# A change to a kernel

A Trainium2 kernel in raw Bass. Each change is traced through the code before it is run; then its result is given, and at the end why.

## The inputs

From the reference program:

~~~python
D_MODEL = 1024
BATCH = 1
SEQ = 512
DEPTH = 2
N_MIXERS = 2
N_META = 16
N_HEADS = 8
HEAD_DIM = D_MODEL // (2 * N_HEADS)
V_DIM = 2 * HEAD_DIM
CONV_WIDTH = 3
CONV_GROUPS = 8
D_FF = 4 * D_MODEL
Q_BLOCK = 128
RMS_EPS = 1e-6
N_ATTN_LAYERS = (DEPTH + 1) // 2
N_CONV_LAYERS = DEPTH // 2
DEPTH_2 = 1
CHUNK = 64
D_MIX = D_MODEL
D_POOL = D_MIX // 2
POOL_WINDOWS = (2, 4, 8, 16)
N_POOL_GROUPS = len(POOL_WINDOWS)
POOL_GROUP = D_POOL // N_POOL_GROUPS
D_RWKV = D_MIX - D_POOL
RWKV_HEAD = 64
N_RWKV_HEADS = D_RWKV // RWKV_HEAD
DECAY_LORA = 64
AAA_LORA = 64
D_SHIFT = 3 * D_RWKV + DECAY_LORA + AAA_LORA
D_IN = 2 * D_POOL + D_SHIFT + D_RWKV
NORM_EPS = 1e-6
GN_EPS = 64e-5
_drawn_inputs = setup_inputs
def setup_inputs(seed=0):
    out = dict(first_inputs(seed))
    for name, value in second_inputs(seed + 1).items():
        if name != "x":
            out[name + "_2"] = value
    return out
def setup_inputs(seed=0):
    import zlib
    import numpy as np
    out = dict(_drawn_inputs(seed))
    spreads = {}
    factors = {'pool_scale_2': 7.931,
     'a0_2': 6.386,
     'k_k_2': 21.71,
     'k_a_2': 3.415,
     'gn_gain_2': 6.109,
     'gn_bias_2': 28.195}
    for name, (base, spread) in spreads.items():
        noise = np.random.default_rng([zlib.crc32(name.encode()), seed]).standard_normal(out[name].shape)
        drawn = base * np.exp(spread * noise) if base else spread * noise
        out[name] = __import__('jax').numpy.asarray(drawn.astype(out[name].dtype))
    for name, factor in factors.items():
        out[name] = (out[name] * factor).astype(out[name].dtype)
    return out
~~~

## The kernel

This version passes the check below. Parts that the changes do not touch are left out, as marked.

~~~python
from contextlib import ExitStack
import math
import numpy as np
import concourse.bass as bass
from concourse import mybir
F32 = mybir.dt.float32
F32R = mybir.dt.float32r
ACT = mybir.ActivationFunctionType
ALU = mybir.AluOpType
P = 128
D = 1024
KT = D // P
META, SEQ = 16, 512
TOK = META + SEQ
# ... lines 15 to 23 left out
SPLIT = META + SEQ // 2
BANK = 512
# ... lines 26 to 29 left out
V_A0, V_KK, V_KA, V_RK, V_GG, V_GB, V_FG = (V_W0 + 4 * i for i in range(1, 8))
V_END = V_FG + 8
C_IDENT, C_ONES, C_DIST = 0, P, 2 * P
C_BLK = C_DIST + TOK
C_MDL, C_MR, C_ME, C_MD = C_BLK + P, C_BLK + 2 * P, C_BLK + 2 * P + 64, C_BLK + 3 * P
C_RESET = C_MD + 64
C_PFIX = C_RESET + SEQ
C_END = C_PFIX + 4 * 16
HD = 64
CH = 64
SUB = 16
NCH = SEQ // CH
PAIRS = 4
GN_EPS = 64e-5
DECAY = math.exp(-0.5)
POOL_W = (2, 4, 8, 16)
PAD = 16
OPEN = 6
LEAD = 4
O2_TILES = [(o, k) for o in range(LEAD) for k in range(KT - 2)] + [(o, KT - 2) for o in range(LEAD)]
O2_TILES += [(o, k) for o in range(LEAD, OPEN + 1) for k in range(KT - 1)] + [(o, KT - 1) for o in range(OPEN + 1)]
O2_TILES += [(KT - 1, k) for k in range(KT)]
O2_EARLY = OPEN * (KT - 1)
def where(cols):
    a, b = cols
    off = BANK - SPLIT
    return [(a, SPLIT, a + off, BANK), (SPLIT, b, BANK, b + off)], slice(a + off, b + off)
def part(cols, half=None):
    return where(cols)[0] if half is None else [where(cols)[0][half]]
# ... lines 59 to 64 left out
def block_slice(cols):
    p = block_part(cols)
    return slice(p[0][2], p[-1][3])
def tokens(cols, half=None, off=0):
    p = part(cols, half)
    return slice(p[0][0] - off, p[-1][1] - off)
# ... lines 71 to 92 left out
def program(nc, xT, vecs, consts, mats, weights, out):
    NBLK = weights.shape[0]
    with ExitStack() as whole:
# ... lines 96 to 101 left out
        con = sb("con", [P, C_END])
# ... lines 103 to 105 left out
        sq = sb("sq", [P, 2, TOK])
        acc = sb("acc", [P, TOK])
        rms = sb("rms", [P, TOK])
        rstd = sb("rstd", [P, 2, TOK])
        t1 = sb("t1", [P, 2, TOK])
        eps_t = sb("eps_t", [P, 2])
# ... lines 112 to 139 left out
        with ExitStack() as mlp:
            ah.append(sb("ah1", [P, KT, NW], F32R, mlp))
            al.append(sb("al1", [P, KT, NW], F32R, mlp))
# ... lines 143 to 146 left out
        with ExitStack() as tri:
            def mats_of(name, *shape):
                return sb(name, [P, *(shape or (NCH, CH))], F32, tri)
# ... lines 150 to 157 left out
        x2h = sb("x2h", [P, KT, SEQ], F32R, second)
        x2l = sb("x2l", [P, KT, SEQ], F32R, second)
        sg, av, cs, Gp, Gt, Gi, k2 = (sb(n, [P, SEQ], F32, second) for n in ("sg", "av", "cs", "Gp", "Gt", "Gi", "k2"))
        kn, tw = acc[:, 0:SEQ], con[0:HD, C_DIST:C_DIST + SEQ]
        z = sb("z", [P, 13, 1 + SEQ], F32, second)
        zu = sb("zu", [P, 4, PAD + SEQ], F32, second)
        gate = sb("gate", [P, 8, SEQ], F32, second)
        BK = sb("BK", [P, PAIRS, NCH, 2, CH], F32, second)
        bonus = sb("bonus", [P, PAIRS, SEQ], F32, second)
        g_end = sb("g_end", [P, PAIRS, NCH], F32, second)
        Sg = sb("Sg", [P, CH], F32, second)
        ET, B8 = (b.rearrange("p (c t) -> p c t", t=CH) for b in (k2[:], z[:, 0, 1:]))
        second.close()
        sgs, avs = (sg[:], sq[:, 1, 0:SEQ]), (av[:], sq[:, 0, 0:SEQ])
# ... lines 172 to 177 stand in the diff
        PV = whole.enter_context(nc.psum_tensor("PV", [P, BANK], F32))
        vec2_loaded = sem("vec2_loaded"); dist_loaded = sem("dist_loaded"); odd_ready = sem("odd_ready")
        vec_loaded = sem("vec_loaded"); con_loaded = sem("con_loaded")
        con2_loaded = sem("con2_loaded"); mat_loaded = sem("mat_loaded")
        h_loaded = [sem(f"h_loaded{k}") for k in range(KT)]
        w_loaded = [sem(f"w_loaded{i}") for i in range(2)]
# ... lines 184 to 207 left out
        def S(name):
            if name not in sems:
                sems[name] = sem(name)
            return sems[name]
        def bank(n):
            return (G[0][:, 0:BANK], G[0][:, BANK:], G[1][:, 0:BANK], G[1][:, BANK:], ST[:, 0:BANK], ST[:, BANK:],
                    PO[:], PV[:])[n]
# ... lines 215 to 218 left out
        def col(v, p):
            return vec[:, v + p:v + p + 1]
        HALF = [slice(0, 4), slice(4, 8)]
        ROW = [slice(0, HD), slice(HD, P)]
        B_IN2, B_O2 = 192, 217
        ident = con[:, C_IDENT:C_IDENT + P]
        ones = con[:, C_ONES:C_ONES + P]
        def gain(layer, n, k):
            if layer == 2:
                return col(V_N2, k)
# ... lines 229 to 246 left out
        def squared_tile(c, j, s4):
            return sq[:, s4 % 2] if c == 0 and j in (2, 3) else t1[:, s4 % 2]
# ... lines 249 to 271 left out
            h = HEADS - 1 if s == TURNS - 1 else (s - 7) // 3
            return h if (s % 3 == 1 and 0 <= h < HEADS - 1) or s == TURNS - 1 else None
        Z_SLOT = [0] + [i + p for p in range(PAIRS) for i in (1, 5, 9)]
        def feature_step(j):
            p, i = divmod(j - 2, 5)
# ... lines 277 to 289 stand in the diff
            steps = [(system_, 0, *t) for t in START]
            for p in range(PAIRS):
# ... lines 292 to 298 stand in the diff
                            steps.append((system_, p + 1, *starts[word]))
                    else:
# ... lines 301 to 316 stand in the diff
        system_, tail_, mix_, out_ = range(4)
        STEPS, ENDS = woven()
        def alpha(p, x, c):
            return z[ROW[x], 1 + p, 1 + CH * c:1 + CH * c + CH]
        def rcv(p, x, c):
            return z[ROW[x], 5 + p, 1 + CH * c:1 + CH * c + CH]
        def state(p, c):
            return z[:, 9 + p, 1 + CH * c:1 + CH * c + CH]
        block = whole.enter_context(nc.Block())
        @block.sync
        def _(sp):
            def load_rows(k):
                sp.dma_start(hres[:, k], xT[k * P:(k + 1) * P, :]).then_inc(h_loaded[k], 16)
            def load_first(b):
                sp.dma_start(raw[:, b], weights[b]).then_inc(w_loaded[b], 16)
            sp.dma_start(vec[:, 0:V_SUBLN], vecs[:, 0:V_SUBLN]).then_inc(vec_loaded, 16)
            load_rows(0)
            load_first(0)
            sp.dma_start(con[:, 0:C_DIST], consts[:, 0:C_DIST]).then_inc(con_loaded, 16)
# ... lines 336 to 338 left out
            sp.dma_start(vec[:, V_SUBLN:], vecs[:, V_SUBLN:]).then_inc(vec2_loaded, 16)
            sp.dma_start(con[:, C_DIST:C_BLK], consts[:, C_DIST:C_BLK]).then_inc(dist_loaded, 16)
            sp.dma_start(con[:, C_BLK:], consts[:, C_BLK:]).then_inc(con2_loaded, 16)
            sp.dma_start(mat[:], mats).then_inc(mat_loaded, 16)
            def load(b, j, s):
                if isinstance(b, int) and b < 2:
                    return
                sp.wait_ge(lo_ready, b - 1)
                src = weights[b] if isinstance(b, int) else weights[bass.ds(b, 1)].rearrange("b p n -> p (b n)")
                sp.dma_start(raw[:, s % 2], src).then_inc(w_loaded[s % 2], 16)
            blocks(sp, 0, NBLK, load)
            for k in LAST_ORDER:
                if k in BESIDE:
                    sp.wait_ge(S("beside_ready"), BESIDE.index(k) + 1)
                else:
                    sp.wait_ge(S("out_ready"), ALONE.index(k) + 1)
                sp.dma_start(out[k * P:(k + 1) * P, :], hres[:, k, META:]).then_inc(stored, 16)
            sp.wait_ge(stored, 16 * KT)
        @block.gpsimd
        def _(pool):
# ... lines 359 to 373 left out
            pool.wait_ge(S("BK_ready"), 4 * PAIRS)
# ... lines 375 to 404 left out
        def _(act):
            def split(b, s):
                if isinstance(b, int):
                    if b >= NBLK:
                        return
                    act.wait_ge(w_loaded[s % 2], 16 * (b // 2 + 1))
                    if b >= 4:
                        act.wait_ge(block_done, b - 3)
                nc.scalar.activation(whi[:, s], raw[:, s % 2], ACT.Copy).then_inc(hi_ready, 1)
            def step(b0, n, evac=None):
                def body(b, j, s):
                    if isinstance(b, int):
                        split(b + HELD, s)
                    else:
# ... lines 419 to 421 left out
                        nc.scalar.activation(whi[:, s], raw[:, s % 2], ACT.Copy).then_inc(hi_ready, 1)
# ... lines 423 to 425 left out
            def stat_root(s, cols, half=None):
# ... lines 427 to 433 left out
                nc.scalar.activation(rms[:, tokens(cols, half)], ST[:, pieces[0][2]:pieces[-1][3]], ACT.Sqrt,
                                     scale=1.0 / D if s % 2 else 1.0 / (32 * D), bias=eps_t[:, 0:1])\
                    .then_inc(rms_ready, 1)
            def sums_copied(s, cols, half):
                act.wait_ge(sq_used, sq_base(s) + KT * (half + 1))
                (_, _, p0, p1), = part(cols, half)
                nc.scalar.activation(t1[:, half, 0:p1 - p0], ST[:, p0:p1], ACT.Copy).then_inc(sums_out, 1)
            def post_squares(b0, i, cols, layer, n):
# ... lines 442 to 450 left out
                def half_square_of(j, half):
# ... lines 452 to 459 left out
                    nc.scalar.activation(sq[:, j % 2, c], m[:, j, c], ACT.Square).then_inc(psq_ready, 1)
                def input_row(k, half):
                    if k < KT:
# ... lines 463 to 465 left out
                        nc.scalar.activation(hi, hres[:, k, c], ACT.Copy, scale=gain(layer, n, k)).then_inc(x_hi, 1)
# ... lines 467 to 526 left out
            for k in range(KT):
                act.wait_ge(h_loaded[k], 16)
                nc.scalar.activation(xh[:, k], hres[:, k], ACT.Copy, scale=gain(0, 0, k)).then_inc(x_hi, 1)
# ... lines 530 to 535 left out
            nc.scalar.activation(t1[:, 0], ST[:, where(ALL)[1]], ACT.Copy).then_inc(sums_out, 1)
# ... lines 537 to 541 left out
            def turned_weights(t):
# ... lines 543 to 550 left out
                nc.scalar.activation(aT[0:META, t % 2, 0, 0:rows], mb[0:META, m0:m0 + rows], ACT.Copy).then_inc(at_copied, 1)
# ... lines 552 to 564 left out
            def exponentials(n):
                rows, w = queries(n % 5)[1], span(n % 5)
                for c in range(2):
# ... lines 568 to 570 left out
                    nc.scalar.activation(prob[0:rows, n % 2, c, 0:w], negs[0:rows, n % 2, c, 0:w], ACT.Exp, scale=-1.0,
                                         bias=nmax[0:rows, c, n:n + 1], accum_out=den[0:rows, c, n:n + 1])\
                        .then_inc(prob_ready, 1)
            def head_high(h):
                act.wait_ge(ot_ready, h + 1)
                nc.scalar.activation(ah[0][:, h, :], ST[:, where(NEED)[1]], ACT.Copy, scale=gsub[:, 0:1]).then_inc(a_hi, 1)
# ... lines 577 to 581 left out
            for s in range(TURNS):
                prev, cur = tiles(s - 1), tiles(s)
                if cur and s % 3 == 0:
# ... lines 585 to 590 left out
                    nc.scalar.activation(vtok[0:META, h % 2, 0, :], G[1][0:META, 0:P], ACT.Copy).then_inc(v_copied, 1)
# ... lines 592 to 628 left out
            for j in range(KT):
# ... lines 630 to 633 left out
                nc.scalar.activation(ah[1][:, j, 0:SEQ], m[:, j, 2:2 + SEQ], ACT.Copy).then_inc(a_hi, 1)
            post_squares(B_CO, 2, OUT, 1, 2)
            mlp(1, OUT, 3, (2, 0))
            for j in range(25):
                split(B_IN2 + j + HELD, (B_IN2 + j) % 4)
                p, i = feature_step(j)
                if j == 1:
                    act.wait_ge(S("shifted"), 1)
                    nc.scalar.activation(tw[:], z[0:HD, 0, 1:], ACT.Tanh).then_inc(S("tanh_ready"), 1)
                if i == 0:
# ... lines 644 to 646 left out
                    nc.scalar.activation(sgs[p % 2], bank(4), ACT.Sigmoid, bias=col(V_W0, p)).then_inc(S("sg_ready"), 1)
                    act.wait_ge(S("aa_ready"), p + 1)
                    nc.scalar.activation(avs[p % 2], bank(5), ACT.Sigmoid, bias=col(V_A0, p)).then_inc(S("av_ready"), 1)
# ... lines 650 to 652 left out
                    nc.scalar.activation(kn[:], z[:, 1 + p, 1:], ACT.Square, scale=col(V_KK, p)).then_inc(S("ksq_ready"), 1)
                if i == 1:
                    act.wait_ge(S("knorm_sum"), p + 1)
                    nc.scalar.activation(kn[:], bank(6), ACT.Sqrt).then_inc(S("kn_ready"), 1)
                    act.wait_ge(S("cp_ready"), p + 1)
                    nc.scalar.activation(Gt[:], cs[:], ACT.Exp, scale=-DECAY).then_inc(S("Gt_ready"), 1)
                    nc.scalar.activation(Gi[:], cs[:], ACT.Exp, scale=DECAY).then_inc(S("Gi_ready"), 1)
                    nc.scalar.activation(Gp[:], Gp[:], ACT.Exp, scale=-DECAY).then_inc(S("Gp_ready"), 1)
                for n in {20: range(4), 21: (4,), 22: (5,), 23: (6,), 24: (7,)}.get(j, ()):
                    act.wait_ge(tile_out, B_IN2 + 18 + n)
                    nc.scalar.activation(gate[:, n], gate[:, n], ACT.Silu).then_inc(S("gate_ready"), 1)
            def copy_out(need, n, done, dst, src):
                act.wait_ge(S(need), n)
                nc.scalar.activation(dst, src, ACT.Copy).then_inc(S(done), 1)
            def system(p, name, g):
                n2 = 2 * p + g + 1
                if name == "turn":
                    act.wait_ge(S("rv_turned"), p + 1)
                    for x in range(2):
                        nc.scalar.activation(UV[p % 2][x][ROW[1 - x]], chunks(bank(0))[ROW[1 - x]], ACT.Copy)\
# ... lines 673 to 690 left out
                    copy_out("q_ready", p + 1, "q_out", BK[:, p, :, 0, :], chunks(bank(4)))
                elif name == "pt":
                    copy_out("pt_ready", p + 1, "pt_out", BK[:, p, :, 1, :], chunks(bank(5)))
            def tail(p, name, c):
                if name == "y":
                    copy_out("y_ready", p + 1, "yt_out", gn_y, bank(7))
# ... lines 697 to 705 stand in the diff
                    act.wait_ge(S("ya_ready"), k + 1)
                else:
                    act.wait_ge(S("yb_ready"), k - 3)
                src = zu[:, k, PAD:] if k < 4 else z[:, 1 + k, 1:]
                nc.scalar.activation(x2h[:, k, :], src, ACT.Copy).then_inc(x_hi, 1)
            for steps in (STEPS, ENDS):
                for kind, n, name, g in steps:
                    if kind == system_:
                        system(n, name, g)
                        if n == PAIRS - 1 and name in ("z2", "q", "pt"):
                            last_high({"z2": g, "q": 2, "pt": 3}[name])
                    elif kind == tail_:
                        tail(n, name, g)
# ... lines 719 to 725 stand in the diff
                        split(b, b % 4)
            last_high(KT - 1)
            for j in range(KT):
                act.wait_ge(tile_out, B_O2 + j + 1)
                if j >= 2:
                    act.wait_ge(psq_added, POST_ADD * 4 + j - 1)
                nc.scalar.activation(sq[:, j % 2, 0:SEQ], hres[:, j, META:], ACT.Square).then_inc(psq_ready, 1)
                if j - 1 in BESIDE:
                    nc.scalar.activation(hres[:, j - 1, META:], hres[:, j - 1, META:], ACT.Copy, scale=col(V_FG, j - 1))\
                        .then_inc(S("rstd_copied"), 1)
            act.wait_ge(post_sum, 9)
            nc.scalar.activation(rms[:, 0:4], G[0][:, 0:4], ACT.Sqrt, scale=1.0 / D, bias=eps_t[:, 0:1]).then_inc(rms_ready, 1)
            act.wait_ge(S("rstd_spread"), 2)
            nc.scalar.activation(t1[:, 0, 0:SEQ], G[1][:, 0:BANK], ACT.Copy).then_inc(S("rstd_copied"), 1)
        @block.vector
        def _(dve):
            def stat_recip(s, cols, half=None):
                c = tokens(cols, half)
                dve.wait_ge(rms_ready, stat_count(s, half))
                nc.vector.reciprocal(rstd[:, s % 2, c], rms[:, c]).then_inc(rstd_ready, 1)
# ... lines 746 to 752 left out
            def add_square(i, j, cols, half=None):
                c = tokens(cols, half, cols[0])
                dve.wait_ge(psq_ready, POST_SQ * i + half_square(j, half))
                if j == 0:
                    nc.vector.tensor_copy(acc[:, c], sq[:, 0, c]).then_inc(psq_added, 1)
                else:
                    dve.wait_ge(psq_added, POST_ADD * i + half_added(j, half) - 1)
                    nc.vector.tensor_tensor(acc[:, c], acc[:, c], sq[:, j % 2, c], ALU.add).then_inc(psq_added, 1)
            def tile_to_m(j, acc_of, c, pos, before, count):
# ... lines 762 to 764 left out
                else:
                    dve.wait_ge(tile_out, j + (before + 1))
                    nc.vector.tensor_tensor(mt, acc_of[:, pos], mt, ALU.add).then_inc(count, 1)
            def out_tiles(b0, cols, before):
                def body(b, j, s):
                    dve.wait_ge(block_done, b + 1)
                    tile_to_m(j, G[s % 2], slice(0, cols[1] - cols[0]), block_slice(cols), before, tile_out)
# ... lines 772 to 776 left out
            def last_tiles(i, b0, cols, before, norm, pre):
# ... lines 778 to 884 left out
            nc.vector.memset(eps_t[:, 0:1], EPS).then_inc(oss_set, 1)
            nc.vector.memset(eps_t[:, 1:2], GN_EPS).then_inc(oss_set, 1)
# ... lines 887 to 901 left out
            for a in range(2):
                nc.vector.tensor_tensor_reduce(lamt[:, a, :], lam[:, a, 0, :], lam[:, a, 1, :], 1.0, 0.0, ALU.mult,
                                               ALU.add, lamd[:, a:a + 1]).then_inc(lam_prod, 1)
# ... lines 905 to 909 left out
            def scale_heads(h):
                hs = slice(5 * h, 5 * h + 5)
                dve.wait_ge(orms_ready, h + 1)
                nc.vector.reciprocal(orstd[:, hs], orms[:, hs]).then_inc(orstd_ready, 1)
# ... lines 914 to 921 left out
            def differences(t):
# ... lines 923 to 925 left out
                nc.vector.reciprocal(rden[0:rows, :, t:t + 1], den[0:rows, :, t:t + 1]).then_inc(coef_step, 1)
# ... lines 927 to 930 left out
                nc.vector.scalar_tensor_tensor(prob[0:rows, t % 2, 1, 0:w], prob[0:rows, t % 2, 1, 0:w],
                                               coef[0:rows, t:t + 1], prob[0:rows, t % 2, 0, 0:w],
                                               ALU.mult, ALU.add).then_inc(a_done, 1)
# ... lines 934 to 937 left out
            for s in range(TURNS):
# ... lines 939 to 946 left out
                for n in cur:
                    h, i = divmod(n, 5)
                    q0, rows = queries(i)
# ... lines 950 to 990 left out
            for j in range(KT):
# ... lines 992 to 999 left out
                nc.vector.tensor_scalar(y, gated[:, 0:SEQ], taps[0], None, ALU.mult).then_inc(conv_step, 1)
# ... lines 1001 to 1005 left out
                nc.vector.tensor_tensor(y, y, own[:, 2:2 + SEQ], ALU.mult).then_inc(conv_step, 1)
# ... lines 1007 to 1026 left out
            for j in range(25):
# ... lines 1028 to 1030 left out
                if 1 <= j <= 13:
# ... lines 1032 to 1039 left out
                    nc.vector.scalar_tensor_tensor(zi[:, 1:], t1[:, i % 2, PAD:], col(V_MU, Z_SLOT[i]), zi[:, 1:], ALU.mult,
                                                   ALU.add).then_inc(S("shifted"), 1)
                p, i = feature_step(j)
                if i == 2 and p or j == 4 + 5 * PAIRS:
                    q = (j - 4) // 5 - 1
                    dve.wait_ge(S("bonus_sum"), q + 1)
                    nc.vector.tensor_tensor(bonus[:, q], bank(7), z[:, 9 + q, 1:], ALU.mult).then_inc(S("bonus_ready"), 1)
# ... lines 1047 to 1049 left out
                if i == 1:
# ... lines 1051 to 1061 left out
                    nc.vector.scalar_tensor_tensor(k2[:], sgs[p % 2], 1.0, zk, ALU.add, ALU.mult).then_inc(S("k2_ready"), 1)
                elif i == 2:
# ... lines 1064 to 1066 left out
                    nc.vector.reciprocal(kn[:], kn[:]).then_inc(S("kr_ready"), 1)
# ... lines 1068 to 1080 left out
                elif i == 4:
                    nc.vector.tensor_copy(g_end[:, p], chunks(Gt[:])[:, :, CH - 1]).then_inc(S("end_ready"), 1)
# ... lines 1083 to 1091 left out
            def mask(c0):
                return con[:, c0:c0 + CH].unsqueeze(1).to_broadcast([P, 4, CH])
            def system(p, name, k):
                n2 = 2 * p + k + 1
                def add_out(need, dst, base, based, done):
                    dve.wait_ge(S(need), n2)
                    dve.wait_ge(S(based), n2)
                    nc.vector.tensor_tensor(dst, chunks(bank(4 + k)[:, 0:4 * CH]), base[:, HALF[k]], ALU.add)\
                        .then_inc(S(done), 1)
                if name == "gram":
                    dve.wait_ge(S("gram_ready"), n2)
                    for x in range(2):
                        r = ROW[x]
# ... lines 1105 to 1115 left out
                elif name == "turn":
                    dve.wait_ge(S("gram_out"), 12 * (p + 1))
                    for x in range(2):
                        r = ROW[x]
                        eye = con[r, C_IDENT + HD * x:C_IDENT + HD * x + HD].unsqueeze(1).to_broadcast([HD, NCH, CH])
                        nc.vector.tensor_tensor(Ya[r], DL[x][r], eye, ALU.add).then_inc(S("y1_out"), 1)
# ... lines 1122 to 1133 left out
                    add_out("z3_ready", Ya[:, HALF[k]], Yb, "y4_out", "z3_out")
            def tail(p, name, c):
                U = UV[p % 2]
                if name == "u":
                    if c == 0:
                        dve.wait_ge(S("q_out"), p + 1)
# ... lines 1140 to 1149 stand in the diff
                            .then_inc(S("u_out"), 1)
                elif name == "s":
                    end = g_end[:, p, c:c + 1]
                    dve.wait_ge(S("s_ready"), (NCH - 1) * p + c + 1)
                    if c == 0:
                        nc.vector.tensor_scalar(state(p, 1), bank(6)[:, CH:2 * CH], end, None, ALU.mult)\
                            .then_inc(S("s_out"), 1)
                    else:
                        dve.wait_ge(S("sg_out"), (NCH - 2) * p + c)
                        nc.vector.scalar_tensor_tensor(state(p, c + 1), bank(6)[:, CH:2 * CH], end, Sg[:], ALU.mult, ALU.add)\
# ... lines 1160 to 1186 stand in the diff
                nc.vector.tensor_tensor(x2l[:, k, :], src, x2h[:, k, :].bitcast(F32), ALU.subtract)\
                    .then_inc(x_ready, 1)
            for steps in (STEPS, ENDS):
                for kind, n, name, g in steps:
                    if kind == system_:
                        system(n, name, g)
                        if n == PAIRS - 1 and name == "q":
                            last_low(0)
                            last_low(1)
                        elif n == PAIRS - 1 and name == "pt":
                            last_low(3)
                    elif kind == tail_:
# ... lines 1199 to 1208 stand in the diff
                        dve.wait_ge(S("gate_ready"), n + 1)
                        nc.vector.scalar_tensor_tensor(zu[:, n, PAD:], bank(6 + n % 2), col(V_POOL, n), gate[:, n], ALU.mult,
                                                       ALU.mult).then_inc(S("ya_ready"), 1)
            last_low(KT - 1)
            for j in range(KT):
                if j < OPEN:
# ... lines 1215 to 1217 left out
                nc.vector.tensor_tensor(hres[:, j, META:], bank(j), hres[:, j, META:], ALU.add).then_inc(tile_out, 1)
# ... lines 1219 to 1221 left out
            nc.vector.reciprocal(rstd[:, 1, 0:4], rms[:, 0:4]).then_inc(rstd_ready, 1)
            dve.wait_ge(S("rstd_spread"), 1)
            for k in ALONE:
                nc.vector.scalar_tensor_tensor(hres[:, k, META:], hres[:, k, META:], col(V_FG, k), G[0][:, BANK:], ALU.mult,
                                               ALU.mult).then_inc(S("out_ready"), 1)
        @block.tensor
        def _(pe):
# ... lines 1229 to 1250 left out
            def post_stat(s, cols, half=None):
# ... lines 1252 to 1259 left out
                for t0, t1_, p0, p1 in part(cols, half):
                    last = nc.tensor.matmul(ST[:, p0:p1], ones, sq[:, 1, t0 - off:t1_ - off], start=False, stop=True,
# ... lines 1262 to 1394 left out
            def scores(n):
                h, i = divmod(n, 5)
                q0, rows = queries(i)
# ... lines 1398 to 1407 left out
                split = BANK - score_start(i)
# ... lines 1409 to 1442 left out
            def turn_values(h):
# ... lines 1444 to 1448 left out
                nc.tensor.transpose(G[1][0:META, 0:P], vT[:, h % 2, 0:META], ident).then_inc(v_turned, 1)
            def turn_head(h, s):
                pe.wait_ge(osc_ready, 5 * (h + 1))
                pe.wait_ge(negs_ready, 10 * HEADS if s == TURNS - 1 else 2 * tiles(s)[0])
                for i in range(5):
                    q0, rows = queries(i)
# ... lines 1455 to 1461 left out
            def quarter(s, i):
                ks = range(2 * i, 2 * i + 2)
# ... lines 1464 to 1476 left out
            def heads_out(j, ks):
                pe.wait_ge(a_ready, ks[-1] + 1)
# ... lines 1479 to 1580 left out
            blk = con[:, C_BLK:C_BLK + P]
            pe.wait_ge(con2_loaded, 16)
            pe.wait_ge(mat_loaded, 16)
            def mm(out_, lhsT, rhs, start=True, stop=True):
                return nc.tensor.matmul(out_, lhsT, rhs, start=start, stop=stop)
            for j in range(25):
# ... lines 1587 to 1597 left out
                if i == 0:
# ... lines 1599 to 1604 left out
                    mm(bank(4), mat[0:HD, ps], tw[:]).then_inc(S("ww_ready"), 1)
                    mm(bank(5), mat[HD:P, ps], z[HD:P, 0, 1:]).then_inc(S("aa_ready"), 1)
                elif i == 1:
# ... lines 1608 to 1610 left out
                    mm(bank(6), blk, kn[:]).then_inc(S("knorm_sum"), 1)
                if i == 1 and p or j == 3 + 5 * PAIRS:
# ... lines 1613 to 1616 left out
                    mm(bank(7), blk, sgs[q % 2]).then_inc(S("bonus_sum"), 1)
# ... lines 1618 to 1632 left out
            def system(p, name, g):
# ... lines 1634 to 1638 left out
                if name == "gram":
                    if p == 0 and g == 0:
                        pe.wait_ge(S("BK_ready"), 4 * PAIRS)
# ... lines 1642 to 1650 left out
                elif name == "lm":
                    if p:
                        pe.wait_ge(S(("q_out", "pt_out")[g]), p)
                    both(at4(4), al, lambda x, c: BK[ROW[x], p, c, x, :], g).then_inc(S("lm_ready"), 1)
                elif name == "turn":
                    pe.wait_ge(S("gram_out"), 12 * p + 12)
                    pe.wait_ge(S("bonus_ready"), PAIRS)
# ... lines 1658 to 1664 left out
                elif name == "D2":
                    if p == 0 and g == 0:
                        pe.wait_ge(S("bonus_ready"), PAIRS)
# ... lines 1668 to 1700 left out
                elif name == "td":
                    pe.wait_ge(S("bk_out"), 2 * p + 1)
                    pe.wait_ge(S("y4_out"), n2)
                    for c in range(4 * g, 4 * g + 4):
                        for x in range(2):
                            t = mm(at4(4)(x, c), of(Yb)(x, c), eye(x, c))
                        for x in range(2):
                            w = mm(at8(0)(x, c), LakT(x, c), UV[p % 2][x][ROW[1 - x], c, :])
# ... lines 1709 to 1729 left out
            def from_state(p, c):
                for x in range(2):
                    mm(at8(7)(x, c), state(p, c)[ROW[x]], rcv(p, x, c), stop=False)
            def from_chunk(p, c):
                for x in range(2):
                    last = mm(at8(7)(x, c), UV[p % 2][x][:, c, :], MR[p % 2][x][:, c, :], start=c == 0)
                return last
            def tail(p, name, c):
                U = UV[p % 2]
                if name == "u" and c:
                    if c == 1:
                        pe.wait_ge(S("pt_out"), p + 1)
                    pe.wait_ge(S("s_out"), (NCH - 1) * p + c)
                    for x in range(2):
                        last = mm(bank(6)[ROW[x], 0:CH], BK[ROW[x], p, c, 1, :], state(p, c)[ROW[x]])
                    last.then_inc(S("u_ready"), 1)
                    from_state(p, c)
                elif name == "s":
                    if p == 0 and c == 0:
                        pe.wait_ge(S("ya_ready"), 3)
                    pe.wait_ge(S("u_out"), 2 * (NCH * p + c + 1))
                    for x in range(2):
                        last = mm(bank(6)[ROW[x], CH:2 * CH], BKt[p % 2][x][:, c, :], U[x][:, c, :])
                    last.then_inc(S("s_ready"), 1)
                    if c == 0:
# ... lines 1755 to 1771 stand in the diff
                    pe.wait_ge(lo_ready, B_O2 + i // KT + 1)
                if o == 0:
                    pe.wait_ge(x_ready, x_base(5) + k + 1)
                if (o, k) == (0, 0):
                    pe.wait_ge(S("q_out"), PAIRS)
# ... lines 1777 to 1782 stand in the diff
                if i % KT == KT - 1:
                    last.then_inc(block_done, 1)
                elif k == KT - 1:
                    last.then_inc(S("sum_ready"), 1)
            for steps in (STEPS, ENDS):
                for kind, n, name, g in steps:
                    if kind == system_:
                        system(n, name, g)
                    elif kind == tail_:
# ... lines 1792 to 1794 left out
                    else:
# ... lines 1796 to 1798 left out
                        mm(bank(6 + n % 2), mat[:, SEQ + P * n:SEQ + P * n + P], (Gt, Gi, cs, Gp)[n][:])\
                            .then_inc(S("mix_ready"), 1)
            for i in range(O2_EARLY, KT * KT):
                last_tile(i)
            pe.wait_ge(psq_added, POST_ADD * 4 + half_added(KT - 2, None))
            for t in range(4):
                mm(G[0][:, t:t + 1], acc[:, P * t:P * t + P], ones[:, 0:1], t == 0, False)
            pe.wait_ge(psq_ready, POST_SQ * 4 + half_square(KT - 1, None))
            for t in range(4):
                last = mm(G[0][:, t:t + 1], sq[:, 1, P * t:P * t + P], ones[:, 0:1], False, t == 3)
            last.then_inc(post_sum, 1)
            pe.wait_ge(rstd_ready, stat_count(9))
            for b in (1, 2):
                for t in range(4):
                    last = mm(bank(b)[:, P * t:P * t + P], rstd[:, 1, t:t + 1].to_broadcast([P, P]), ident)
# ... lines 1814 to 1819 left out
def kernel(**inputs):
# ... lines 1821 to 1826 left out
    mu = layout(a["shift_mu_2"])[:, [12, *range(4, 8), *range(0, 4), *range(8, 12)]]
    second = [layout(a[n]) for n in ("w0_2", "a0_2", "k_k_2", "k_a_2", "r_k_2", "gn_gain_2", "gn_bias_2", "final_gain_2")]
    vecs = np.ascontiguousarray(np.concatenate([layout(a["norm_g"]), layout(a["subln_g"]), conv, lam,
                                                layout(a["norm_gain_2"]), layout(a["pool_scale_2"]), mu, *second], axis=1))
    mats = np.concatenate([np.concatenate([a["w_up_2"][0], a["a_up_2"][0]], axis=0),
                           a["pool_w_2"][0].transpose(1, 0, 2).reshape(P, SEQ)], axis=1)
# ... lines 1833 to 1859 left out
    last = weight_blocks(a["w_out_2"][0])
    last = np.stack([last[o, :, k * P:k * P + P] for o, k in O2_TILES])
# ... lines 1862 to 1865 left out
    for name, v in (("xT", xT), ("vecs", vecs), ("consts", consts), ("mats", mats), ("weights", weights)):
        arrays[name + "_dram"] = v
        args.append(nc.dram_tensor(name + "_dram", v.shape, F32, kind="ExternalInput").ap())
    args.append(nc.dram_tensor("out_dram", (D, SEQ), F32, kind="ExternalOutput").ap())
# ... lines 1870 to 1872 left out
~~~

## The check

Each version is built for the chip and then run in the instruction-level simulator with its race detector on. The run must end, and the outputs must be finite and agree with the reference within bounds. A version can fail by a data race, a semaphore race, a deadlock, NaN or inf, wrong values, a read of memory that it has not written, or a refusal by the build. The simulator fills memory that was never written with NaN and refuses most reads of bytes that still belong to an earlier tile.

## Change 1, to the kernel above

~~~diff
--- before.py
+++ after.py
@@ -172,6 +172,7 @@
         at_ = sq[:, 0, 0:SEQ].rearrange("p (c t) -> p c t", t=CH)
         Wm = rstd[:, 1, 0:SEQ].rearrange("p (c t) -> p c t", t=CH)
         gn_y, gn_sd, gn_c = acc[:, 0:SEQ], rms[:, 0:SEQ], rstd[:, 0, 0:SEQ]
+        gn_root, gn_rstd = rms[:, SEQ:SEQ + 8], rms[:, SEQ + 8:SEQ + 16]
         G = [whole.enter_context(nc.psum_tensor(f"G{i}", [P, 2 * BANK], F32)) for i in range(2)]
         ST = whole.enter_context(nc.psum_tensor("ST", [P, 2 * BANK], F32))
         PO = whole.enter_context(nc.psum_tensor("PO", [P, BANK], F32))
@@ -277,13 +278,13 @@
             return (p, i) if j >= 2 and p < PAIRS else (None, None)
         START = [("gram", 0), ("gram", 1), ("lm", 0), ("lm", 1)]
         CHAIN = [("u", 0)] + [(n, c + d) for c in range(NCH - 1) for n, d in (("s", 0), ("u", 1))]
-        TAIL = CHAIN + [("y", 0), ("mu", 0), ("sq", 0), ("var", 0), ("sd", 0)] + [("norm", i) for i in range(7)]
+        NORM = ("y", "mu", "sq", "var", "sd", "rs", "sp", "gn", "bo", "ga")
+        TAIL = CHAIN + [(n, 0) for n in NORM]
         MIXES = {"ht1": 0, "z10": 1, "z11": 2, "z20": 3}
-        CLOSING = ("norm1", "norm2", "norm3")
-        LATE = ('norm4', 'norm5', 'norm6')
-        PERIOD = ("u0 D20 D21 D40 norm4 D41 s0 turn0 u1 norm5 D80 y20 D81 s1 norm6 y21 y30 u2 bk0 y31 s2 u3 "
-                  "y40 s3 u4 y41 td0 s4 td1 u5 ht0 s5 ht1 u6 z10 z11 s6 z20 z21 u7 z30 z31 y0 gram0 q0 mu0 "
-                  "sq0 gram1 lm0 pt0 var0 lm1 sd0 norm0 norm1 norm2 norm3").split()
+        LATE = ("gn0", "bo0", "ga0")
+        PERIOD = ("u0 gn0 D20 D21 s0 turn0 u1 bo0 D40 s1 y20 u2 D41 s2 y21 u3 D80 ga0 y30 D81 s3 y31 u4 bk0 s4 "
+                  "y40 u5 y41 td0 s5 td1 u6 ht0 s6 ht1 u7 z10 z11 y0 z20 z21 mu0 sq0 z30 z31 gram0 q0 var0 sd0 "
+                  "rs0 gram1 lm0 pt0 sp0 lm1").split()
         def woven():
             tails = {n + str(g): (n, g) for n, g in TAIL}
             starts = {n + str(g): (n, g) for n, g in START}
@@ -292,7 +293,7 @@
                 for word in PERIOD:
                     if word in tails:
                         q = p - 2 if word in LATE else p - 1
-                        if q >= 0 and not (p == PAIRS - 1 and word in CLOSING):
+                        if q >= 0:
                             steps.append((tail_, q, *tails[word]))
                     elif word in starts:
                         if p + 1 < PAIRS:
@@ -301,16 +302,16 @@
                         steps.append((system_, p, word[:-1], int(word[-1])))
                     if p == 0 and word in MIXES:
                         steps.append((mix_, MIXES[word], "mix", 0))
-            other = []
-            closing = {0: 1, 1: 2, 3: 3, 5: 4, 7: 5, 9: 6}
-            for i, t in enumerate(TAIL):
+            closing = {("u", 1): "bo", ("s", 1): "ga"}
+            other = [(tail_, PAIRS - 2, "gn", 0)]
+            for t in TAIL:
                 other.append((tail_, PAIRS - 1, *t))
-                if i in closing:
-                    other.append((tail_, PAIRS - 2, "norm", closing[i]))
+                if t in closing:
+                    other.append((tail_, PAIRS - 2, closing[t], 0))
             ends, n = [], 0
             for i, t in enumerate(other):
                 ends.append(t)
-                more = min(n + (4 if i == 0 else 1 if i < len(other) - 5 else 2), O2_EARLY)
+                more = min(n + (4 if i == 0 else 1 if i < len(other) - 11 else 2), O2_EARLY)
                 ends += [(out_, j, "out", 0) for j in range(n, more)]
                 n = more
             return steps, ends + [(out_, j, "out", 0) for j in range(n, O2_EARLY)]
@@ -697,9 +698,12 @@
                 elif name == "sq":
                     act.wait_ge(S("yc_ready"), p + 1)
                     nc.scalar.activation(gn_sd, gn_c, ACT.Square).then_inc(S("ysq_ready"), 1)
+                elif name == "u" and 0 < c < NCH - 1:
+                    act.wait_ge(S("s_out"), (NCH - 1) * p + c)
+                    nc.scalar.activation(Sg[:], state(p, c), ACT.Copy, scale=g_end[:, p, c:c + 1]).then_inc(S("sg_out"), 1)
                 elif name == "sd":
-                    act.wait_ge(S("var_ready"), p + 1)
-                    nc.scalar.activation(gn_sd, bank(7), ACT.Sqrt, scale=1.0 / HD, bias=eps_t[:, 1:2])\
+                    act.wait_ge(S("gn_sum"), 2 * p + 2)
+                    nc.scalar.activation(gn_root, bank(7)[:, 0:8], ACT.Sqrt, scale=1.0 / HD, bias=eps_t[:, 1:2])\
                         .then_inc(S("sd_ready"), 1)
             def last_high(k):
                 if k < 4:
@@ -719,7 +723,7 @@
                         if n == PAIRS - 2 and name == "sd":
                             last_high(4)
                             last_high(5)
-                        elif n == PAIRS - 2 and (name, g) == ("norm", 6):
+                        elif n == PAIRS - 2 and name == "ga":
                             last_high(6)
                     elif kind == out_ and n % KT == KT - 1:
                         b = B_O2 + n // KT + 4
@@ -1140,10 +1144,6 @@
                         for x in range(2):
                             nc.vector.tensor_copy(U[x][ROW[x], 0, :], BK[ROW[x], p, 0, 0, :]).then_inc(S("u_out"), 1)
                         return
-                    if c < NCH - 1:
-                        dve.wait_ge(S("s_out"), (NCH - 1) * p + c)
-                        nc.vector.tensor_scalar(Sg[:], state(p, c), g_end[:, p, c:c + 1], None, ALU.mult)\
-                            .then_inc(S("sg_out"), 1)
                     dve.wait_ge(S("u_ready"), (NCH - 1) * p + c)
                     for x in range(2):
                         nc.vector.tensor_tensor(U[x][ROW[x], c, :], bank(6)[ROW[x], 0:CH], BK[ROW[x], p, c, 0, :], ALU.add)\
@@ -1160,27 +1160,24 @@
                             .then_inc(S("s_out"), 1)
                 elif name == "mu":
                     dve.wait_ge(S("yt_out"), p + 1)
-                    dve.wait_ge(S("mu_ready"), p + 1)
+                    dve.wait_ge(S("gn_sum"), 2 * p + 1)
                     nc.vector.scalar_tensor_tensor(gn_c, bank(7), -1.0 / HD, gn_y, ALU.mult, ALU.add)\
                         .then_inc(S("yc_ready"), 1)
-                elif name == "norm":
-                    if c < 4:
-                        if c == 0:
-                            dve.wait_ge(S("sd_ready"), p + 1)
-                        q = slice(P * c, P * c + P)
-                        nc.vector.reciprocal(gn_y[:, q], gn_sd[:, q]).then_inc(S("rs_ready"), 1)
-                    elif c == 4:
-                        dve.wait_ge(S("rs_ready"), 4 * (p + 1))
-                        nc.vector.scalar_tensor_tensor(gn_c, gn_c, col(V_GG, p), gn_y, ALU.mult, ALU.mult)\
-                            .then_inc(S("yn_ready"), 1)
-                    elif c == 5:
-                        dve.wait_ge(S("yn_ready"), p + 1)
-                        nc.vector.scalar_tensor_tensor(gn_c, gn_c, col(V_GB, p), bonus[:, p], ALU.add, ALU.add)\
-                            .then_inc(S("yw_ready"), 1)
-                    else:
-                        dve.wait_ge(S("yw_ready"), p + 1)
-                        dve.wait_ge(S("gate_ready"), 5 + p)
-                        nc.vector.tensor_tensor(z[:, 5 + p, 1:], gn_c, gate[:, 4 + p], ALU.mult).then_inc(S("yb_ready"), 1)
+                elif name == "rs":
+                    dve.wait_ge(S("sd_ready"), p + 1)
+                    nc.vector.reciprocal(gn_rstd, gn_root).then_inc(S("rs_ready"), 1)
+                elif name == "gn":
+                    dve.wait_ge(S("gn_spread"), p + 1)
+                    nc.vector.scalar_tensor_tensor(gn_c, gn_c, col(V_GG, p), bank(7), ALU.mult, ALU.mult)\
+                        .then_inc(S("yn_ready"), 1)
+                elif name == "bo":
+                    dve.wait_ge(S("yn_ready"), p + 1)
+                    nc.vector.scalar_tensor_tensor(gn_c, gn_c, col(V_GB, p), bonus[:, p], ALU.add, ALU.add)\
+                        .then_inc(S("yw_ready"), 1)
+                elif name == "ga":
+                    dve.wait_ge(S("yw_ready"), p + 1)
+                    dve.wait_ge(S("gate_ready"), 5 + p)
+                    nc.vector.tensor_tensor(z[:, 5 + p, 1:], gn_c, gate[:, 4 + p], ALU.mult).then_inc(S("yb_ready"), 1)
             def last_low(k):
                 src = zu[:, k, PAD:] if k < 4 else z[:, 1 + k, 1:]
                 dve.wait_ge(x_hi, x_base(5) + k + 1)
@@ -1199,10 +1196,10 @@
                         tail(n, name, g)
                         if n == PAIRS - 2 and name == "mu":
                             last_low(2)
-                        elif n == PAIRS - 2 and (name, g) == ("norm", 0):
+                        elif n == PAIRS - 2 and name == "rs":
                             last_low(4)
                             last_low(5)
-                        elif n == PAIRS - 1 and (name, g) == ("u", 5):
+                        elif n == PAIRS - 1 and (name, g) == ("u", 2):
                             last_low(6)
                     elif kind == mix_:
                         dve.wait_ge(S("mix_ready"), n + 1)
@@ -1755,17 +1752,26 @@
                         if p == 0:
                             pe.wait_ge(S("ya_ready"), 4)
                         else:
-                            pe.wait_ge(S("sd_ready"), p)
+                            pe.wait_ge(S("yn_ready"), p)
                     from_chunk(p, c)
                 elif name == "y":
                     pe.wait_ge(S("u_out"), 2 * NCH * (p + 1))
                     from_chunk(p, NCH - 1).then_inc(S("y_ready"), 1)
                 elif name == "mu":
                     pe.wait_ge(S("yt_out"), p + 1)
-                    mm(bank(7), blk, gn_y).then_inc(S("mu_ready"), 1)
+                    mm(bank(7), blk, gn_y).then_inc(S("gn_sum"), 1)
                 elif name == "var":
                     pe.wait_ge(S("ysq_ready"), p + 1)
-                    mm(bank(7), blk, gn_sd).then_inc(S("var_ready"), 1)
+                    for t in range(4):
+                        last = mm(bank(7)[:, 2 * t:2 * t + 2], gn_sd[:, P * t:P * t + P], con[:, C_BLK:C_BLK + P:HD])
+                    last.then_inc(S("gn_sum"), 1)
+                elif name == "sp":
+                    pe.wait_ge(S("rs_ready"), p + 1)
+                    for t in range(4):
+                        for x in range(2):
+                            rs = gn_rstd[:, 2 * t + x:2 * t + x + 1].to_broadcast([P, HD])
+                            last = mm(bank(7)[ROW[x], P * t:P * t + P], rs, ident)
+                    last.then_inc(S("gn_spread"), 1)
             def last_tile(i):
                 o, k = O2_TILES[i]
                 if i % KT == 0:
@@ -1777,6 +1783,8 @@
                     pe.wait_ge(S("pt_out"), PAIRS)
                 if (o, k) == (OPEN, 0):
                     pe.wait_ge(S("sd_ready"), PAIRS)
+                if (o, k) == (KT - 1, 0):
+                    pe.wait_ge(S("yn_ready"), PAIRS)
                 w, ws = (B_O2 + i // KT) % 4, slice(P * (i % KT), P * (i % KT) + P)
                 for q, (wt, xt) in enumerate(((whi, x2h), (whi, x2l), (wlo, x2h))):
                     last = mm(bank(o), wt[:, w, ws], xt[:, k, :], k == 0 and q == 0, k == KT - 1 and q == 2)
~~~

### Trace

1. Hunks in order.
 - New views `gn_root` = `rms[:, 512:520]` and `gn_rstd` = `rms[:, 520:528]`.
 - TAIL and PERIOD are rewritten: norm0..norm6 give way to rs, sp, gn, bo, ga, and LATE is gn/bo/ga. CLOSING is gone.
 - `woven` loses the CLOSING filter, and the ends list is re-spaced.
 - ACT: the Sg scaling moves in at "u"; sd reads `bank(7)[:, 0:8]`; the last_high(6) trigger is renamed to "ga".
 - DVE: the Sg scaling is removed; mu waits `gn_sum`; rs/gn/bo/ga replace norm; last_low(4), (5), (6) triggers are changed.
 - PE: s0 waits `yn_ready`; var becomes four matmuls of two columns; sp is new; `last_tile` gains a wait for bank 7.

2. Spaces and shapes. TOK = 528, so 520:528 ends exactly at the row's end. `gn_sd` covers 0:512, disjoint from both views. In var, `con[:, C_BLK:C_BLK + P:HD]` takes block columns 0 and 64, giving [128, 2]. With lhsT `gn_sd[:, P*t:P*t+P]` the output is [128 tokens, 2 heads], and four of them fill columns 0..7. Each uses start=True; clearing the bank's bits keeps the data of the earlier column pairs (PSUM page of the Trainium skill), and none of them accumulates. The values are right.

3. sp. `rs` is one column broadcast to [P, 64], and rhs is `ident`. Output[m, n] = sum over k of rs[k]·I[k, n] = rs[n], written to ROW[x], columns P*t on. Each head's 64 partitions receive its token rstd. The write comes after `rs_ready` p+1, which follows `sd_ready`, which is ACT's read of columns 0:8. No read of bank 7 is overtaken.

4. Reuse of bank 7. gn on DVE reads `bank(7)` as its only PSUM tensor, after `gn_spread` p+1. The next writer is `from_chunk(p, 0)` at s0, behind `pe.wait_ge(S("yn_ready"), p)`. In PERIOD gn0 (pair p-2) comes before s0 (pair p-1), so gn of the previous pair is issued first. Mixes at p = 0 use bank 7 when no tail runs. Tile (7, 0) waits `yn_ready` PAIRS. These orders hold.

5. gn_sum: mu adds one and var adds one per pair. DVE waits 2p+1 and ACT 2p+2; only PE increments, and var is issued after `ysq_ready`, which follows DVE's mu. For p = 0: 1, 2; for p = 3: 7, 8. The counts agree.

6. Sg on ACT. At u c (c = 1..6) ACT waits s_out 7p+c and increments sg_out; DVE at s c waits 6p+c. Pair 0: u1 waits 1 and makes sg_out 1; s1 waits 1 and makes s_out 2. At u6, s_out 6 leads to sg_out 6, and s6 waits 6. Pair 1: u1 waits 8, and s_out 7 was pair 0's s6, the last reader of Sg. Is an old Sg overwritten while it is read? No: each write waits for the s_out that its reader made. `scale=g_end[...]` is a per-partition operand of the same form as `col(...)`.

7. gn_root and gn_rstd reuse. rs(p) rewrites `gn_rstd` after DVE itself waited `gn_spread` in gn(p-1), so sp(p-1) has finished. sd(p) rewrites `gn_root` after gn_sum 2p+2, which lies behind PE's earlier wait on rs_ready. Both are ordered.

8. Rows for the last projection follow PERIOD positions, so the moved words matter. ACT: `if n == PAIRS - 1 and name in ("z2", "q", "pt")` calls last_high with z2 g → 0 and 1, q → 2, pt → 3. DVE: last_low(0) and (1) come after q of n = 3, last_low(3) after pt, and the unchanged `if n == PAIRS - 2 and name == "mu": last_low(2)`. mu of pair 2 is woven into period p = 3 (q = p-1 = 2). Does it still stand after q0?

9. Old order: "z30 z31 y0 gram0 q0 mu0", so q0 preceded mu0. New order: "z10 z11 y0 z20 z21 mu0 sq0 z30 z31 gram0 q0 var0". mu0 now precedes z30, z31 and q0. In period 3 DVE runs mu(2), then last_low(2), whose first wait is `dve.wait_ge(x_hi, x_base(5) + k + 1)`, that is base+3. By that position ACT has issued last_high(0) at z20 and last_high(1) at z21: base+2. The third increment is last_high(2), which ACT issues only after `copy_out("q_ready", p + 1, ...)` for p = 3, so it needs q_ready 4.

10. Can PE raise q_ready 4 while DVE stands in that wait? ACT's q copy reads `chunks(bank(4))`, so PE's q writes bank 4. DVE's z3 step, `add_out("z3_ready", Ya[:, HALF[k]], Yb, "y4_out", "z3_out")`, reads `bank(4 + k)`, bank 4 for k = 0, and stands behind last_low(2) in DVE's queue at z30. PE issues z30 before q0. PE's q would need z3_out, both to leave bank 4 intact and because Ya is the solved block. The PE lines of q are left out, so the wait itself is not seen; without it the passing version would have had q overwrite bank 4 beside DVE's unfinished read. The cycle is then DVE last_low(2) → x_hi base+3 → ACT q copy → q_ready 4 → z3_out → DVE z3, queued behind last_low(2). VectorE's queue is strict FIFO (PSUM page of the Trainium skill), so z3 cannot pass it.

11. Could some other increment supply x_hi? last_high(4) and (5) come at sd of pair 2, after q0 in ACT's own queue; last_high(3) is at pt0, later still. None is ahead. A side effect is also that last_low(2) would precede last_low(0) in x_ready, but it never gets that far.

12. Remaining triggers. last_high(4), (5) at sd(2) wait yb_ready 1 and 2; ga(0) is in period 2 and ga(1) earlier in period 3, so they are met. last_low(4), (5) at rs(2) follow them. last_high(6) at ga(2) after s1 of the ends, and last_low(6) at u2 of pair 3, are in order. Only last_low(2) was left at a word that moved ahead of its source.

13. Weighing: the arithmetic of the new norm, the Sg move and the bank 7 orders all trace clean. The stale last_low(2) trigger makes DVE wait on an ACT row that stands behind the q step, which in turn needs DVE's later z3. That is independent of timing. The one unseen link is PE's wait in q, strongly implied by the shared bank 4. Forecast: the run stops in a deadlock in period 3.

Verdict before the run: it deadlocks (chance of passing: 5 in 100).

### Result

The version deadlocked.

~~~text
DeadlockException: Deadlock detected!
simulate(): machine quiescent with 14 timeline(s) still parked — deadlock:
  Core 0: ACT waits for PE, PE waits for DVE, DVE waits for ACT.
  The program has branches, so an instruction said to be still to come may never run.
  Core 0: ACT is stuck at I-2981 (Activation, kernel.py:667): q_ready (Sem202) is 3 and must be >= 4. PE I-17708 (Matmult, kernel.py:1582) would add 1, but comes 16 instructions after I-17692, where PE is stuck.
  Core 0: PE is stuck at I-17692 (EventSemaphor
~~~

## Trying a fix

Steps 9 and 10 found it: ACT I-2981 sees `q_ready` 3, needing 4; PE sticks at I-17692, 16 instructions earlier; the message is cut there. `last_low(2)` must follow q0. Likewise sd0/rs0 now precede pt0, so rows 4 and 5 overtake row 3; trigger them at sp.

~~~diff
--- before.py
+++ after.py
@@ -721,5 +721,5 @@
                     elif kind == tail_:
                         tail(n, name, g)
-                        if n == PAIRS - 2 and name == "sd":
+                        if n == PAIRS - 2 and name == "sp":
                             last_high(4)
                             last_high(5)
@@ -1195,7 +1195,7 @@
                     elif kind == tail_:
                         tail(n, name, g)
-                        if n == PAIRS - 2 and name == "mu":
+                        if n == PAIRS - 2 and name == "rs":
                             last_low(2)
-                        elif n == PAIRS - 2 and name == "rs":
+                        elif n == PAIRS - 2 and name == "sp":
                             last_low(4)
                             last_low(5)
~~~

In period 3 the order becomes q0, rs0, pt0, sp0. ACT then makes rows 0, 1, 2, 3, 4, 5 and DVE follows in the same order, so every `x_hi` and `x_ready` count names its own row. `tail` does nothing for "sp" in the printed ACT and DVE branches. No space changes. The remaining risk is a left-out wait or bank reuse in the reordered system words, which the deadlock could have hidden. Chance of passing: 85 in 100.

The patched version passed the check.

The run confirms that the patched order ends without deadlock, race or wrong values; it was not run on a chip. It cures the fault by placing the row steps where their counts can be supplied, and adds no wait. The new norm and the `Sg` move stay. Rows 2, 4 and 5 give up their earlier places in the woven order. No run tested the row 4 and 5 hunks alone, so their need is read from code.

## Why change 1 failed

A wait must not stand, in its engine's queue, ahead of work that its increment needs. The rule follows from the in-order queues: whatever stands behind the wait cannot help to meet it. The passing kernel had the same trigger, but its order `z30 z31 y0 gram0 q0 mu0` put q0 first.

A second rule concerns the counts: `x_hi` and `x_ready` carry no row names, so a wait for base + k + 1 by itself proves row k only if row k is among the first k + 1 rows issued. For every row at once, that means the order 0, 1, 2 and on. The old order kept it, with pt0 ahead of sd0.

A chip would hang too: VectorE's queue is strict FIFO by the PSUM page of the Trainium skill (not run).

The trace in hindsight. Steps 8 to 10 decided it and name the reported cycle; PE's link in step 10 was inferred from left-out lines, and the message confirms only that PE waits for DVE.

Step 12 is false: "Only last_low(2) was left at a word that moved ahead of its source". `sd0 rs0` now also precede `pt0`, so the rows' high parts come in the order 0, 1, 2, 4, 5, 3. `last_low(5)` at `rs` needs base + 6, while the `sd` rows bring the count only to base + 5; pt's `last_high(3)` must supply the sixth. Low rows 4 and 5 would then precede 3, so a PE wait for base + 4 could be met by row 4. The patched version lacks this: those rows come at sp, after pt. Whether it would fail alone is not run.

To carry over. When a hand-woven step order changes, list every action triggered by a moved word and check that its counted wait can still be met without any work that stands behind it in its own queue, and that each count still proves the row it is taken for.
